# A change to a kernel

A Trainium2 kernel in raw Bass. Each change is traced through the code before it is run; then its result is given, and at the end why.

## The inputs

From the reference program:

~~~python
D_MODEL = 1024
BATCH = 1
SEQ = 256
DEPTH = 2
N_A_LAYERS = DEPTH // 2
N_B_LAYERS = DEPTH - N_A_LAYERS
RET_HEADS = 4
RET_QK_DIM = D_MODEL // RET_HEADS
RET_V_DIM = 2 * RET_QK_DIM
RET_CHUNK = 128
RET_THETA = 10000.0
RET_IN_WIDTH = 2 * RET_HEADS * RET_QK_DIM + 2 * RET_HEADS * RET_V_DIM
DIFF_HEADS = 8
DIFF_HEAD_DIM = D_MODEL // (2 * DIFF_HEADS)
DIFF_V_DIM = 2 * DIFF_HEAD_DIM
ROPE_THETA = 500000.0
ROPE_DIM = DIFF_HEAD_DIM // 4
Q_BLOCK = 128
PEER_HEADS = 8
PEER_N_KEYS = 128
PEER_N_EXPERTS = PEER_N_KEYS * PEER_N_KEYS
PEER_KEY_DIM = 256
PEER_TOPK = 16
PEER_CHUNK = 128
DN_ALPHA = (2 * DEPTH) ** 0.25
DN_BETA = (8 * DEPTH) ** -0.25
LN_EPS = 1e-5
CHUNK = 64
N_MIXERS = 2
N_MLA_LAYERS = (DEPTH + 1) // 2
N_FOX_LAYERS = DEPTH // 2
D_FF = 256 * ((8 * D_MODEL // 3 + 255) // 256)
PLE_DIM = 256
MLA_HEADS = 8
MLA_NOPE = 128
MLA_ROPE = 64
MLA_V = 128
MLA_Q_LORA = 256
MLA_KV_LORA = 128
ROPE_THETA_2 = 10000.0
FOX_HEADS = 8
FOX_HEAD_DIM = 128
IDX_DIM = 32
def setup_inputs(seed=0):
    out = dict(first_inputs(seed))
    for name, value in second_inputs(seed + 1).items():
        if name != "x":
            out[name + "_2"] = value
    for name, value in third_inputs(seed + 2).items():
        if name != "x":
            out[name + "_3"] = value
    return out
def setup_inputs(seed=0):
    import zlib
    import numpy as np
    out = dict(_drawn_inputs(seed))
    spreads = {}
    factors = {'diff_subln_g': 3.03,
     'mla_q_norm_2': 3.38,
     'mix_norm_3': 2.704,
     'conf_b_pw1_3': 3.858,
     'conf_conv_b_3': 4.665}
    for name, (base, spread) in spreads.items():
        noise = np.random.default_rng([zlib.crc32(name.encode()), seed]).standard_normal(out[name].shape)
        drawn = base * np.exp(spread * noise) if base else spread * noise
        out[name] = __import__('jax').numpy.asarray(drawn.astype(out[name].dtype))
    for name, factor in factors.items():
        out[name] = (out[name] * factor).astype(out[name].dtype)
    return out
~~~

## The kernel

This version passes the check below. Parts that the changes do not touch are left out, as marked.

~~~python
import math
from contextlib import ExitStack
import numpy as np
import concourse.bass as bass
from concourse import mybir
P = 128
SEQ = 256
TT = SEQ // P
D = 1024
KD = D // P
RING = 4
HIGHS = 3
LOWS = 2
PERIOD = 12
UNIT = 1024
PIECE = 512
D_FF = 2816
N_KEYS = 128
# ... lines 19 to 24 stand in the diff
LAM_INIT = 0.8 - 0.6 * math.exp(-0.3)
F32 = mybir.dt.float32
F32R = mybir.dt.float32r
U32 = mybir.dt.uint32
I32 = mybir.dt.int32
ACT = mybir.ActivationFunctionType
ALU = mybir.AluOpType
AX = mybir.AxisListType.X
def constant_tables():
# ... lines 34 to 60 left out
RESIDENT = ("ident", "iota", "causal", "upper", "ones", "cos_att", "sin_att", "cos_idx", "sin_idx", "inv_freq")
# ... lines 62 to 67 left out
class Counter:
    def __init__(self, sem):
        self.sem = sem
        self.planned = 0
    def reserve(self, n):
        base = self.planned
        self.planned += n
        return base
class Own:
    def __init__(self, eng, sem):
        self.eng, self.sem, self.n = eng, sem, 0
# ... lines 79 to 84 left out
class Core:
    def __init__(self, nc, ctx, dram):
        self.nc, self.ctx, self.dram = nc, ctx, dram
# ... lines 88 to 90 left out
        def sb(name, shape, dt=F32):
            return ctx.enter_context(nc.sbuf_tensor(name, shape, dt))
        self.x = sb("x", [P, TT, D])
        self.xT = (sb("xT_high", [P, KD, SEQ], F32R), sb("xT_low", [P, KD, SEQ], F32R))
        self.ring = sb("ring", [P, RING, UNIT])
        self.high = sb("high", [P, HIGHS, UNIT], F32R)
        self.low = sb("low", [P, LOWS, UNIT], F32R)
        self.arena = sb("arena", [P, 32768])
        self.scratch = sb("scratch", [P, 3 * SEQ + 512])
        self.tables = {}
        tables = constant_tables()
        tables = {name: tables[name] for name in RESIDENT}
        self.n_const = sum(v.shape[1] for v in tables.values())
        self.const = sb("const", [P, self.n_const])
        at = 0
# ... lines 106 to 110 left out
        at = 0
# ... lines 112 to 115 left out
        self.activated = sb("activated", [P, 2, SEQ])
        self.hidden = (sb("hidden_high", [P, 2, SEQ], F32R), sb("hidden_low", [P, 2, SEQ], F32R))
        self.small = sb("small", [P, 256])
# ... lines 119 to 124 left out
        self.acc = ctx.enter_context(nc.psum_tensor("acc", [P, TT, 1024], F32))
        self.bank = ctx.enter_context(nc.psum_tensor("bank", [P, 4, 512], F32))
# ... lines 127 to 129 left out
        self.units_multiplied = self.sem("units_multiplied")
        self.stage_done = self.sem("stage_done")
    def sem(self, name):
        return self.ctx.enter_context(self.nc.semaphore(name))
    def counter(self, name):
        if name not in self.counters:
            self.counters[name] = Counter(self.sem(name))
        return self.counters[name]
    def at(self, off, *dims):
        n = int(np.prod(dims))
        v = self.arena[:, off:off + n]
        return shaped(v, *dims)
    def rows_at(self, n):
        return self.arena[:, 30720 + n * D:30720 + (n + 1) * D]
    def round_unit(self, act, unit, i=0):
# ... lines 145 to 149 left out
    def take_remainder(self, eng, unit, i=0):
# ... lines 151 to 156 left out
    def unit_parts(self, unit, lo, hi):
        return self.high[:, unit % HIGHS, lo:hi], self.low[:, unit % LOWS, lo:hi]
    def take_units(self, n):
        u = self.units
        self.units += n
        return u
def shaped(v, *dims):
# ... lines 164 to 170 left out
    before, after = names[:axis - 1], names[axis - 1:]
# ... lines 172 to 176 left out
    shape = list(grown.shape)
    shape[axis] = n
    return grown.to_broadcast(shape)
def parts(pair, *cut):
    return tuple(v[cut] for v in pair)
def product(pe, out, lhsT, rhs, start, stop):
    pe.matmul(out, lhsT[0], rhs[0], start=start, stop=False)
    pe.matmul(out, lhsT[0], rhs[1], start=False, stop=False)
    return pe.matmul(out, lhsT[1], rhs[0], start=False, stop=stop)
class Stage:
    def __init__(self, core):
        self.core = core
        self.index = len(core.stages)
        core.stages.append(self)
        self.plan()
    def plan(self):
        pass
    def enter(self, eng):
        if self.index:
            eng.wait_ge(self.core.stage_done, self.index)
    def tensor(self, pe):
        pass
    def vector(self, dve, own):
        pass
    def scalar(self, act, own):
        pass
    def gpsimd(self, pool, own):
        pass
    def ready(self, pe, unit, i=0):
        pe.wait_ge(self.core.unit_ready[unit % LOWS], i * (PERIOD // LOWS) + unit // LOWS + 1)
    def round_next(self, act, n, i=0):
        self.core.round_unit(act, n + HIGHS, i)
    def remainder_next(self, dve, n, i=0):
        self.core.take_remainder(dve, n + LOWS, i)
    def weights_end(self):
        return self.unit0 + self.unit_count
    def last_remainders(self, pool, first):
        for unit in range(first, self.weights_end() + LOWS):
# ... lines 215 to 224 left out
        for unit in range(HIGHS):
            c.round_unit(act, unit)
    def gpsimd(self, pool, own):
        for unit in range(LOWS):
            self.core.take_remainder(pool, unit)
class Fetch(Stage):
    def __init__(self, core, dst, src):
        self.dst, self.src = dst, src
        super().__init__(core)
    def plan(self):
        self.loaded = self.core.counter("fetched")
        self.loaded0 = self.loaded.reserve(16)
    def gpsimd(self, pool, own):
        self.enter(pool)
        pool.dma_start(self.dst, self.src).then_inc(self.loaded.sem, 16)
    def vector(self, dve, own):
        self.enter(dve)
        dve.wait_ge(self.loaded.sem, self.loaded0 + 16)
        dve.tensor_copy(self.core.small[:, 0:1], self.core.const[:, 0:1]).then_inc(self.core.stage_done, 1)
class Transpose(Stage):
    def __init__(self, core, src, dst, chunks, gain=None):
        self.src, self.dst, self.chunks, self.gain = src, dst, chunks, gain
        super().__init__(core)
    def plan(self):
        self.groups = [(t, c0, min(4, self.chunks - c0)) for t in range(TT) for c0 in range(0, self.chunks, 4)]
        self.turned = self.core.counter("tile_transposed")
        self.turned0 = self.turned.reserve(len(self.groups))
        self.plan_copies()
# ... lines 253 to 279 left out
    def __init__(self, core, src, chunks=KD, gain=None, at=0, held=28672):
        self.held = core.at(held, 4, 512)
        super().__init__(core, src, parts(core.xT, slice(None), slice(at, at + chunks)), chunks, gain)
# ... lines 283 to 287 left out
        self.rounded = self.core.counter("transpose_rounded")
        self.rounded0 = self.rounded.reserve(n)
# ... lines 290 to 322 left out
    def __init__(self, core, src, at):
        self.src, self.dst = src, parts(core.xT, slice(None), slice(at, at + src.shape[1]))
        super().__init__(core)
    def plan(self):
        self.rounded = self.core.counter("operand_rounded")
        self.rounded0 = self.rounded.reserve(1)
    def scalar(self, act, own):
        self.enter(act)
        act.activation(self.dst[0], self.src, ACT.Copy).then_inc(self.rounded.sem, 1)
    def vector(self, dve, own):
        self.enter(dve)
        dve.wait_ge(self.rounded.sem, self.rounded0 + 1)
        dve.tensor_tensor(self.dst[1], self.src, self.dst[0].bitcast(F32), ALU.subtract).then_inc(
            self.core.stage_done, 1)
class Norm(Stage):
    def __init__(self, core, entries, kind, eps, rows=()):
        self.entries, self.kind, self.eps, self.rows = entries, kind, eps, rows
        super().__init__(core)
# ... lines 341 to 355 left out
    def scalar(self, act, own):
        c, n = self.core, len(self.entries)
        self.enter(act)
        act.wait_ge(self.measured.sem, self.measured0 + 1)
        act.activation(c.root[:, 0:n], c.power[:, 0:n], ACT.Sqrt).then_inc(self.rooted.sem, 1)
    def vector(self, dve, own):
# ... lines 362 to 391 left out
        if self.rows:
# ... lines 393 to 396 left out
            for k in range(len(self.rows)):
                row = c.rows_at(k)
                for e, (_, dst) in enumerate(self.entries):
                    last = dve.tensor_tensor(dst, dst, row, ALU.add if k else ALU.mult)
# ... lines 401 to 410 left out
class TokenMajor(Stage):
    engine = "scalar"
    def __init__(self, core, lhs, kc, widths):
        self.lhs, self.kc, self.widths = lhs, kc, widths
        super().__init__(core)
    def plan(self):
        c = self.core
        self.blocks = len(self.widths)
        self.unit_count = -(-self.kc * self.blocks // 2)
        self.unit0 = c.take_units(self.unit_count)
# ... lines 421 to 424 left out
    def tensor(self, pe):
# ... lines 426 to 428 left out
        for b, width in enumerate(self.widths):
            if b >= 2:
                pe.wait_ge(self.freed.sem, self.freed0 + b - 1)
            for k in range(self.kc):
# ... lines 433 to 437 left out
                for t in range(TT):
                    mm = product(pe, c.acc[:, t, (b % 2) * PIECE:(b % 2) * PIECE + width],
# ... lines 440 to 443 left out
    def evacuate(self, eng, own, b):
        c, width = self.core, self.widths[b]
        for t in range(TT):
            got = c.acc[:, t, (b % 2) * PIECE:(b % 2) * PIECE + width]
# ... lines 448 to 453 left out
        for unit in range(self.unit0, self.weights_end()):
# ... lines 455 to 463 left out
        for unit in range(self.unit0, self.weights_end()):
# ... lines 465 to 470 left out
    def gpsimd(self, pool, own):
        self.last_remainders(pool, max(self.weights_end(), self.unit0 + LOWS))
class Project(TokenMajor):
    def __init__(self, core, lhs, kc, widths, dst, funcs=None):
        self.dst = dst
        self.funcs = funcs or [ACT.Copy] * len(widths)
        super().__init__(core, lhs, kc, widths)
    def keep(self, act, own, b, t, got):
        return act.activation(self.dst[:, t, b * PIECE:b * PIECE + got.shape[-1]], got, self.funcs[b])
class AddTo(TokenMajor):
    engine = "vector"
    def __init__(self, core, lhs, kc, x_scale=1.0):
        self.x_scale = x_scale
        super().__init__(core, lhs, kc, [PIECE] * (D // PIECE))
    def keep(self, dve, own, b, t, got):
        x = self.core.x[:, t, b * PIECE:(b + 1) * PIECE]
        return dve.scalar_tensor_tensor(x, x, self.x_scale, got, ALU.mult, ALU.add)
class GatedAdd(TokenMajor):
    engine = "vector"
    def __init__(self, core, lhs, kc, gate, product):
        self.gate, self.product = gate, product
        super().__init__(core, lhs, kc, [PIECE] * (D // PIECE))
    def keep(self, dve, own, b, t, got):
# ... lines 494 to 498 left out
class FeatureMajor(Stage):
    def __init__(self, core, rhs, kc, chunks, dst, scales=None):
        self.rhs, self.kc, self.chunks, self.dst = rhs, kc, chunks, dst
        self.scales = scales or [1.0] * chunks
        super().__init__(core)
    def plan(self):
        c = self.core
        self.unit_count = -(-self.kc * self.chunks // 8)
        self.unit0 = c.take_units(self.unit_count)
# ... lines 508 to 511 left out
    def tensor(self, pe):
# ... lines 513 to 515 left out
        for j in range(self.chunks):
            if j >= self.slots:
                pe.wait_ge(self.freed.sem, self.freed0 + j - self.slots + 1)
            for k in range(self.kc):
# ... lines 520 to 523 left out
                mm = product(pe, self.slot(j), c.unit_parts(unit, (f % 8) * P, (f % 8 + 1) * P),
                             parts(self.rhs, slice(None), k), start=(k == 0), stop=(k == self.kc - 1))
                if f % 8 == 7 or f == pieces - 1:
                    mm.then_inc(c.units_multiplied, 1)
# ... lines 528 to 533 left out
    def scalar(self, act, own):
        c = self.core
        self.enter(act)
        for unit in range(self.unit0, self.weights_end()):
            if unit < self.weights_end() - 1:
                self.round_next(act, unit)
            for j in range(self.chunks):
                if self.last_unit(j) == unit:
                    act.wait_ge(c.units_multiplied, unit + 1)
                    act.activation(self.dst[:, j, :], self.slot(j), ACT.Copy, scale=self.scales[j]).then_inc(
                        c.stage_done if j == self.chunks - 1 else self.freed.sem, 1)
        self.round_next(act, self.weights_end() - 1)
    def vector(self, dve, own):
        self.enter(dve)
        for unit in range(self.unit0, self.weights_end() - LOWS):
            self.remainder_next(dve, unit)
# ... lines 550 to 557 stand in the diff
        c = self.core
        self.per = self.firsts + 1
        self.unit_count = self.per * self.chunks
        self.unit0 = c.take_units(self.unit_count)
        self.body = PERIOD // self.per
        assert (self.chunks - 2) % self.body == 0 and self.body % 2 == 0
        self.activated = c.counter("chunk_activated")
        self.activated0 = self.activated.reserve(self.chunks)
        self.multiplied = c.counter("hidden_multiplied")
        self.multiplied0 = self.multiplied.reserve(self.chunks)
        self.rounded = c.counter("hidden_rounded")
        self.rounded0 = self.rounded.reserve(self.chunks)
        self.hidden = c.counter("hidden_ready")
        self.hidden0 = self.hidden.reserve(self.chunks)
# ... lines 572 to 577 left out
    def tensor(self, pe):
        core = self.core
        self.enter(pe)
        def first_products(c, i=0):
            for a in range(self.firsts):
                unit = self.first_unit(c) + a
                self.ready(pe, unit, i)
                for k in range(KD):
                    mm = product(pe, self.first_bank(c, a), core.unit_parts(unit, k * P, (k + 1) * P),
                                 parts(core.xT, slice(None), k), start=(k == 0), stop=(k == KD - 1))
                mm.then_inc(core.units_multiplied, 1)
        def last_product(c, i=0):
            pe.wait_ge(self.hidden.sem, i * self.body + self.hidden0 + c + 1)
            unit = self.last_unit(c)
            self.ready(pe, unit, i)
            for t in range(TT):
                for h in range(2):
# ... lines 595 to 601 stand in the diff
        last_product(0)
        with pe.Fori(0, (self.chunks - 2) // self.body) as i:
            for c in range(1, 1 + self.body):
                first_products(c + 1, i)
                last_product(c, i)
        last_product(self.chunks - 1)
    def scalar(self, act, own):
        core = self.core
        self.enter(act)
        def firsts(c, i=0, steady=True):
            unit = self.first_unit(c)
            self.round_next(act, unit, i)
            act.wait_ge(core.units_multiplied, i * PERIOD + unit + 1)
            if steady:
                act.wait_ge(self.hidden.sem, i * self.body + self.hidden0 + c - 1)
            act.activation(core.activated[:, c % 2, :], self.first_bank(c, 0), self.func).then_inc(self.activated.sem, 1)
            for a in range(1, self.firsts):
                self.round_next(act, unit + a, i)
        firsts(0, steady=False)
        firsts(1, steady=False)
# ... lines 622 to 627 left out
    def vector(self, dve, own):
        core = self.core
        self.enter(dve)
        def hide(c, i=0, steady=True):
            unit = self.first_unit(c)
            dve.wait_ge(self.activated.sem, i * self.body + self.activated0 + c + 1)
            if self.gates is None:
                dve.wait_ge(core.units_multiplied, i * PERIOD + unit + 2)
# ... lines 636 to 638 left out
            value = core.activated[:, c % 2, :]
            dve.tensor_tensor(value, value, other, ALU.mult).then_inc(self.multiplied.sem, 1)
            dve.wait_ge(self.multiplied.sem, i * self.body + self.multiplied0 + c + 1)
            if steady:
                dve.wait_ge(core.units_multiplied, i * PERIOD + self.last_unit(c - 2) + 1)
            high, low = parts(core.hidden, slice(None), c % 2)
            dve.tensor_copy(high, value).then_inc(self.rounded.sem, 1)
            dve.wait_ge(self.rounded.sem, i * self.body + self.rounded0 + c + 1)
            dve.tensor_tensor(low, value, high.bitcast(F32), ALU.subtract).then_inc(self.hidden.sem, 1)
        def firsts(c, i=0, steady=True):
# ... lines 649 to 651 left out
        firsts(0, steady=False)
        firsts(1, steady=False)
# ... lines 654 to 658 left out
        dve.wait_ge(core.units_multiplied, self.last_unit(self.chunks - 1) + 1)
        for t in range(TT):
            x = core.x[:, t, :]
            if self.out_scale != 1.0:
                last = dve.scalar_tensor_tensor(x, core.acc[:, t, :], self.out_scale, x, ALU.mult, ALU.add)
            else:
                last = dve.scalar_tensor_tensor(x, x, self.x_scale, core.acc[:, t, :], ALU.mult, ALU.add)
            if t < TT - 1:
                own.step(last)
        last.then_inc(core.stage_done, 1)
    def gpsimd(self, pool, own):
        self.last_remainders(pool, self.weights_end() + 1)
class KeyScores(Stage):
    def __init__(self, core, queries, subkeys, src, scores):
        self.queries, self.subkeys, self.src, self.scores = queries, subkeys, src, scores
        super().__init__(core)
    def plan(self):
# ... lines 676 to 680 left out
        self.kept = c.counter("key_scores_kept")
        self.kept0 = self.kept.reserve(7)
    def gpsimd(self, pool, own):
        pool.wait_ge(self.core.stage_done, self.index - 1)
        pool.dma_start(self.subkeys, self.src).then_inc(self.loaded.sem, 16)
    def tensor(self, pe):
# ... lines 687 to 689 left out
        for g in range(8):
            t, q = g // 4, g % 4
            if g >= 4:
                pe.wait_ge(self.kept.sem, self.kept0 + g - 3)
            for j in range(4):
                mm = pe.matmul(c.bank[:, q, j * P:(j + 1) * P], self.queries[:, 4 * q + j, t * P:(t + 1) * P],
                               self.subkeys[:, 4 * q + j, :], start=True, stop=True)
            mm.then_inc(self.scored.sem, 1)
    def scalar(self, act, own):
        c = self.core
        self.enter(act)
        for g in range(8):
            t, q = g // 4, g % 4
            act.wait_ge(self.scored.sem, self.scored0 + g + 1)
# ... lines 704 to 711 stand in the diff
        self.shifted = c.counter("gates_shifted")
# ... lines 713 to 731 stand in the diff
        self.part = take(2, rows // 2, n)
        self.shift = take(rows // 2, n)
        self.gate = take(rows // 2, n)
        self.total = take(1, rows // 2)
        self.inverse = take(1, rows // 2)
    def top16(self, dve, own, values, rest, best, best_at, rows):
        for r in range(rows):
            own.step(dve.max(best[:, r, 0:8], values[:, r, :]))
        own.settle()
# ... lines 741 to 750 left out
    def vector(self, dve, own):
# ... lines 752 to 755 left out
        keys = self.keys.rearrange("p t h s n -> p (t h) s n")
# ... lines 757 to 762 left out
        dve.tensor_tensor(self.shift, self.top, self.top[:, :, 0:1].to_broadcast([P, groups, n]),
                          ALU.subtract).then_inc(self.shifted.sem, 1)
# ... lines 765 to 772 left out
        iota = c.tables["iota"][:, 0:n]
        for s in range(2):
            own.step(dve.tensor_tensor(hit, spread(self.part[:, s, :, :], 3, n),
                                       spread(spread(iota, 1, n), 1, groups), ALU.is_equal))
            own.settle()
            own.step(dve.tensor_tensor(hit, hit, spread(keys[:, :, s, :], 2, n), ALU.mult))
            own.settle()
            for t in range(TT):
                g = slice(t * PEER_HEADS, (t + 1) * PEER_HEADS)
                own.step(dve.tensor_reduce(self.routes[:, t, 1 + s, :].rearrange("p (g r) -> p g r", r=n),
# ... lines 783 to 788 stand in the diff
        own.settle()
        for t in range(TT):
            g = slice(t * PEER_HEADS, (t + 1) * PEER_HEADS)
            last = dve.tensor_tensor(self.routes[:, t, 0, :].rearrange("p (g r) -> p g r", r=n), self.gate[:, g, :],
                                     spread(self.inverse[:, 0, g], 2, n), ALU.mult)
# ... lines 794 to 859 stand in the diff
        super().__init__(core)
    def plan(self):
        self.turned = self.core.counter("second_tile_rotated")
        self.turned0 = self.turned.reserve(1)
    def part(self, eng, own, t, at):
        r = self.r
        done = []
        for view in self.views:
            heads = view.shape[2]
            one, two = view[:, t, :, 0:r], view[:, t, :, r:2 * r]
# ... lines 870 to 880 left out
    def gpsimd(self, pool, own):
        self.enter(pool)
        size = sum(4 * v.shape[2] * self.r for v in self.views)
        self.part(pool, own, 1, self.products + size).then_inc(self.turned.sem, 1)
    def vector(self, dve, own):
# ... lines 886 to 888 left out
        dve.tensor_copy(self.core.small[:, 0:1], self.core.const[:, 0:1]).then_inc(self.core.stage_done, 1)
class RetentionScores(Stage):
    HEADS, VD = 4, 512
    def __init__(self, core, qT, kT, v, decay, y, held):
        self.qT, self.kT, self.v, self.decay, self.y, self.held = qT, kT, v, decay, y, held
        super().__init__(core)
    def plan(self):
# ... lines 896 to 902 left out
        self.kept = c.counter("head_kept")
        self.kept0 = self.kept.reserve(self.HEADS - 1)
    BLOCKS = ((0, 0), (0, 1), (1, 1))
    def tensor(self, pe):
        c = self.core
        self.enter(pe)
        def score(h):
            if h >= 2:
                pe.wait_ge(self.decayed.sem, self.decayed0 + h - 1)
            for n, (j, i) in enumerate(self.BLOCKS):
                for k in range(2):
                    mm = pe.matmul(c.bank[:, h % 2, n * P:(n + 1) * P], self.kT[:, 2 * h + k, j * P:(j + 1) * P],
                                   self.qT[:, 2 * h + k, i * P:(i + 1) * P], start=(k == 0), stop=(k == 1))
            mm.then_inc(self.scored.sem, 1)
        def mix(h):
            pe.wait_ge(self.decayed.sem, self.decayed0 + h + 1)
            if h >= 1:
                pe.wait_ge(self.kept.sem, self.kept0 + h)
            for n, (j, i) in enumerate(self.BLOCKS):
                mm = pe.matmul(c.bank[:, 2 + i, :], self.held[:, h % 2, n * P:(n + 1) * P],
# ... lines 923 to 947 left out
class Multiply(Stage):
    def __init__(self, core, out, a, b):
        self.out, self.a, self.b = out, a, b
        super().__init__(core)
    def plan(self):
        self.second = self.core.counter("second_tile_multiplied")
        self.second0 = self.second.reserve(1)
    def gpsimd(self, pool, own):
        self.enter(pool)
        pool.tensor_tensor(self.out[:, 1], self.a[:, 1], self.b[:, 1], ALU.mult).then_inc(self.second.sem, 1)
# ... lines 958 to 962 left out
class Attention(Stage):
    HEADS = 8
    SPANS = ((0, P), (P, 3 * P))
    def __init__(self, core, terms, mask, scale, value, out, dv, scratch, maps=1, lam=None, row_add=None):
        self.terms, self.mask, self.scale, self.value, self.out, self.dv = terms, mask, scale, value, out, dv
        self.scratch, self.maps, self.lam, self.row_add = scratch, maps, lam, row_add
        super().__init__(core)
    def plan(self):
        c, n = self.core, self.HEADS
        self.marks = {}
        for name in ("scored", "maxed", "exped", "turned", "turned_kept", "mixed"):
            counter = c.counter("attention_" + name)
# ... lines 975 to 979 left out
        at = self.scratch
# ... lines 981 to 1117 left out
    def __init__(self, core, dst, copies):
        self.dst, self.copies = dst, copies
        super().__init__(core)
# ... lines 1121 to 1129 left out
    def __init__(self, core, neg_lam, gain, products):
        self.neg_lam, self.gain, self.products = neg_lam, gain, products
        super().__init__(core)
    def plan(self):
        c = self.core
        self.row = c.at(28928, 256)
        self.loaded, self.dotted, self.exped = (c.sem(n) for n in ("lambda_loaded", "lambda_dotted", "lambda_exped"))
# ... lines 1137 to 1162 left out
    def __init__(self, core, cos, sin, held):
        self.cos, self.sin, self.held = cos, sin, held
        super().__init__(core)
    def plan(self):
        c = self.core
        self.loaded, self.reduced = c.sem("positions_loaded"), c.sem("angles_reduced")
# ... lines 1169 to 1180 left out
        ang, turns, low, arg = (self.held[:, n, :] for n in range(4))
# ... lines 1182 to 1207 left out
    def __init__(self, core, cum, neg, pick, held):
        self.cum, self.neg, self.pick, self.held = cum, neg, pick, held
        super().__init__(core)
    def plan(self):
        c = self.core
        self.unit_count = 1
        self.unit0 = c.take_units(self.unit_count)
# ... lines 1215 to 1246 left out
        z, low, ln, logs = (self.held[:, n] for n in range(4))
# ... lines 1248 to 1271 left out
class SelectKeys(Stage):
    H = 8
    def __init__(self, core, qT, kT, w, mask, scratch):
        self.qT, self.kT, self.w, self.mask, self.scratch = qT, kT, w, mask, scratch
        super().__init__(core)
# ... lines 1277 to 1302 left out
    def vector(self, dve, own):
# ... lines 1304 to 1307 left out
        for h in range(self.H):
# ... lines 1309 to 1311 left out
            for i, (lo, hi) in enumerate(Attention.SPANS):
# ... lines 1313 to 1315 left out
                else:
                    last = dve.scalar_tensor_tensor(score, self.relu[:, h % 2, lo:hi], w, score, ALU.mult, ALU.add)
# ... lines 1318 to 1335 left out
class ShortConv(Stage):
    CH, TAPS = 4, 3
    def __init__(self, core, bcu, padded, held, out):
        self.bcu, self.padded, self.held, self.out = bcu, padded, held, out
        super().__init__(core)
# ... lines 1341 to 1357 left out
class GluConv(Stage):
    TAPS, MINE = 31, 5
    def __init__(self, core, ag, sig, padded, products, out):
        self.ag, self.sig, self.padded, self.products, self.out = ag, sig, padded, products, out
        super().__init__(core)
# ... lines 1363 to 1367 left out
    def scalar(self, act, own):
# ... lines 1369 to 1378 left out
        def multiply(n, i=0, steady=True):
# ... lines 1380 to 1383 left out
            act.activation(self.products[:, slot, ch, :], self.padded[:, self.MINE + ch, bass.ds(tap, SEQ)], ACT.Copy,
                           scale=c.col["conf_conv"][:, bass.ds(tap + (self.MINE + ch) * self.TAPS, 1)]).then_inc(
# ... lines 1386 to 1415 left out
    def gpsimd(self, pool, own):
        c, theirs = self.core, KD - self.MINE
        self.enter(pool)
        def add(n, i=0, first=False):
# ... lines 1420 to 1423 left out
            acc = self.out[:, self.MINE + ch, :]
# ... lines 1425 to 1430 left out
class TransposeSwish(Transpose):
    def __init__(self, core, src, held, gain, bias):
        self.bias = bias
        super().__init__(core, src, held, KD, gain)
    def plan_copies(self):
        assert len(self.groups) <= 4
        self.swished, self.rounded = self.core.sem("swish_ready"), self.core.sem("swish_rounded")
# ... lines 1438 to 1449 left out
    def vector(self, dve, own):
        self.enter(dve)
        high, low = self.core.xT
        for g, (t, c0, n) in enumerate(self.groups):
# ... lines 1454 to 1457 left out
            last = dve.tensor_tensor(low[cut], self.dst[cut], high[cut].bitcast(F32), ALU.subtract)
# ... lines 1459 to 1461 left out
class BackTranspose(Stage):
    def __init__(self, core, src, dst):
        self.src, self.dst = src, dst
        super().__init__(core)
    def plan(self):
        self.turned = self.core.counter("tile_transposed")
        self.turned0 = self.turned.reserve(4)
# ... lines 1469 to 1477 left out
    def vector(self, dve, own):
# ... lines 1479 to 1486 left out
        last.then_inc(c.stage_done, 1)
class AddRow(Stage):
    def __init__(self, core, row):
        self.row = row
        super().__init__(core)
    def plan(self):
        self.loaded = self.core.counter("rows_loaded")
        self.loaded0 = self.loaded.reserve(16)
    def gpsimd(self, pool, own):
        c = self.core
        self.enter(pool)
        pool.dma_start(c.rows_at(0), c.dram["rows"][self.row:self.row + 1, :].to_broadcast([P, D])).then_inc(
            self.loaded.sem, 16)
    def vector(self, dve, own):
# ... lines 1501 to 1504 left out
        dve.tensor_tensor(c.x[:, 1, :], c.x[:, 1, :], c.rows_at(0), ALU.add).then_inc(c.stage_done, 1)
class Store(Stage):
    def scalar(self, act, own):
# ... lines 1508 to 1510 left out
        act.dma_start(c.dram["out"].rearrange("(t p) d -> p t d", p=P), c.x[:, :, :]).then_inc(stored, 16)
# ... lines 1512 to 1514 left out
def post_norm(c, layer, which):
    n = 2 * layer + which
    Norm(c, rows_of(c), "ln", 1e-5, rows=(ROWS["ln_g"] + n, ROWS["ln_b"] + n))
    TransposeSplit(c, c.x)
def pre_norm(c, gain):
    y = c.at(26624, TT, D)
    Norm(c, [(c.x[:, t, :], y[:, t, :]) for t in range(TT)], "rms", 1e-6)
    TransposeSplit(c, y, gain=gain)
def peer(c, layer):
# ... lines 1524 to 1537 stand in the diff
def heads(v, n):
    return v.rearrange("p t (h d) -> p t h d", h=n)
def at_tile(ap):
    return lambda i: ap[:, i * P:(i + 1) * P]
def first_block(c):
    TransposeSplit(c, c.x)
    retention(c)
    post_norm(c, 0, 0)
    peer(c, 0)
# ... lines 1547 to 1551 left out
def retention(c):
    proj = c.at(0, TT, 6144)
    tables = c.at(30720, 2048)
# ... lines 1555 to 1591 left out
def second_block(c):
    for layer in range(2):
# ... lines 1594 to 1598 left out
        gate, gated, pT = c.at(0, TT, D), c.at(2048, TT, D), c.at(4096, 2, SEQ)
# ... lines 1600 to 1604 left out
def mla(c):
    low = c.at(0, TT, 512)
# ... lines 1607 to 1650 left out
    for layer in range(2):
# ... lines 1652 to 1691 left out
def build(nc, dram, plan=None):
    with ExitStack() as ctx:
# ... lines 1694 to 1706 left out
        def _(sp):
            def load(unit, i=0):
                if unit >= RING:
                    sp.wait_ge(c.unit_ready[unit % LOWS], i * (RING // LOWS) + (unit - RING) // LOWS + 1)
# ... lines 1711 to 1747 left out
def standing_units(w):
    k, n = w.shape
    chunks = -(-n // P)
# ... lines 1751 to 1755 left out
    return pieces.reshape(-1, 8, P, P).transpose(0, 2, 1, 3).reshape(-1, P, UNIT)
def loop_units(firsts, last):
    n = len(last)
    out = [f[0] for f in firsts]
    for c in range(n):
        if c + 1 < n:
            out += [f[c + 1] for f in firsts]
        out.append(last[c])
    return np.stack(out)
# ... lines 1765 to 1771 stand in the diff
    yield moving_units(i["ret_w_in"][0])
    yield moving_units(i["ret_w_out"][0][:D])
    yield moving_units(i["ret_w_out"][0][D:])
    yield from peer_units(i["peer_w_q"][0], i["peer_u"][0], i["peer_v"][0])
    yield moving_units(i["diff_w_q"][0])
    yield moving_units(i["kv_w"])
    yield moving_units(i["diff_w_out"][0])
    yield from peer_units(i["peer_w_q"][1], i["peer_u"][1], i["peer_v"][1])
    for layer in range(2):
# ... lines 1781 to 1800 left out
    for layer in range(2):
        gate, up, down = (i[f"ffn_w_{n}_3"][layer] for n in ("gate", "up", "down"))
# ... lines 1803 to 1830 left out
def arrays_of(i):
    tables = constant_tables()
# ... lines 1833 to 1843 left out
def kernel(**inputs):
# ... lines 1845 to 1848 left out
    dram = {n.removesuffix("_dram"): nc.dram_tensor(n, a.shape, mybir.dt.from_np(a.dtype), kind="ExternalInput").ap()
            for n, a in arrays.items()}
    dram["out"] = nc.dram_tensor("out_dram", (SEQ, D), F32, kind="ExternalOutput").ap()
# ... lines 1852 to 1855 left out
~~~

## The check

Each version is built for the chip and then run in the instruction-level simulator with its race detector on. The run must end, and the outputs must be finite and agree with the reference within bounds. A version can fail by a data race, a semaphore race, a deadlock, NaN or inf, wrong values, a read of memory that it has not written, or a refusal by the build. The simulator fills memory that was never written with NaN and refuses most reads of bytes that still belong to an earlier tile.

## Change 1, to the kernel above

~~~diff
--- before.py
+++ after.py
@@ -19,6 +19,7 @@
 TOPK = 16
 PEER_HEADS = 8
 DSA_TOPK = 64
+AHEAD = 3 * PERIOD
 NEG = -1.0e30
 MARK = -3.0e38
 DN_ALPHA = 4.0 ** 0.25
@@ -550,8 +551,8 @@
     def gpsimd(self, pool, own):
         self.last_remainders(pool, max(self.weights_end(), self.unit0 + LOWS))
 class ExpertLoop(Stage):
-    def __init__(self, core, chunks, firsts, func, x_scale, out_scale, gates=None):
-        self.chunks, self.firsts, self.func = chunks, firsts, func
+    def __init__(self, core, chunks, firsts, func, x_scale, out_scale, gates=None, begun=False):
+        self.chunks, self.firsts, self.func, self.begun = chunks, firsts, func, begun
         self.x_scale, self.out_scale, self.gates = x_scale, out_scale, gates
         super().__init__(core)
     def plan(self):
@@ -595,7 +596,7 @@
                     mm = product(pe, core.acc[:, t, h * PIECE:(h + 1) * PIECE],
                                  parts(core.hidden, slice(None), c % 2, slice(t * P, (t + 1) * P)),
                                  core.unit_parts(unit, h * PIECE, (h + 1) * PIECE),
-                                 start=(c == 0), stop=(c == self.chunks - 1))
+                                 start=(c == 0 and not self.begun), stop=(c == self.chunks - 1))
             mm.then_inc(core.units_multiplied, 1)
         first_products(0)
         first_products(1)
@@ -704,8 +705,8 @@
             act.activation(self.scores[:, t, 4 * q:4 * q + 4, :], shaped(c.bank[:, q, :], 4, P), ACT.Copy).then_inc(
                 c.stage_done if g == 7 else self.kept.sem, 1)
 class Route(Stage):
-    def __init__(self, core, scores, routes, scratch):
-        self.scores, self.routes, self.scratch = scores, routes, scratch
+    def __init__(self, core, scores, routes, scratch, store):
+        self.scores, self.routes, self.scratch, self.store = scores, routes, scratch, store
         super().__init__(core)
     def plan(self):
         c = self.core
@@ -713,19 +714,23 @@
         self.shifted0 = self.shifted.reserve(1)
         self.exped = c.counter("gates_exponentiated")
         self.exped0 = self.exped.reserve(1)
+        self.unit_count = self.ahead = self.store.shape[1]
+        self.unit0 = c.take_units(self.unit_count)
+        self.activated = c.counter("chunk_activated")
+        self.activated0 = self.activated.reserve(self.ahead)
+        rows, n = 2 * 16, TOPK
+        self.rest = c.at(0, rows, P)
+        self.sums_rest = c.at(0, rows // 2, n * n)
         at = self.scratch
-        rows, n = 2 * 16, TOPK
         def take(*dims):
             nonlocal at
             v = c.at(at, *dims)
             at += int(np.prod(dims))
             return v
-        self.rest = take(rows, P)
         self.best = take(rows, n)
         self.best_at = take(rows, n).bitcast(U32)
         self.keys = take(TT, PEER_HEADS, 2, n)
         self.sums = take(rows // 2, n * n)
-        self.sums_rest = take(rows // 2, n * n)
         self.top = take(rows // 2, n)
         self.top_at = take(rows // 2, n).bitcast(U32)
         self.part_at = take(2, rows // 2 * n).bitcast(U32)
@@ -783,6 +788,7 @@
                                            hit[:, g, :, :], AX, ALU.add))
             own.settle()
         dve.wait_ge(self.exped.sem, self.exped0 + 1)
+        dve.wait_ge(self.activated.sem, self.activated0 + self.ahead)
         own.step(dve.tensor_reduce(self.total[:, 0, :], self.gate, AX, ALU.add))
         own.settle()
         own.step(dve.reciprocal(self.inverse[:, 0, :], self.total[:, 0, :]))
@@ -794,66 +800,187 @@
             if t < TT - 1:
                 own.step(last)
         last.then_inc(c.stage_done, 1)
-    def scalar(self, act, own):
+    def tensor(self, pe):
+        c = self.core
+        self.enter(pe)
+        def first_products(n, i=0, steady=True):
+            if steady:
+                pe.wait_ge(self.activated.sem, i * PERIOD + self.activated0 + n - 3)
+            unit = self.unit0 + n
+            self.ready(pe, unit, i)
+            for k in range(KD):
+                mm = product(pe, c.bank[:, n % 4, 0:SEQ], c.unit_parts(unit, k * P, (k + 1) * P),
+                             parts(c.xT, slice(None), k), start=(k == 0), stop=(k == KD - 1))
+            mm.then_inc(c.units_multiplied, 1)
+        for n in range(PERIOD):
+            first_products(n, steady=n >= 4)
+        with pe.Fori(0, self.ahead // PERIOD - 1) as i:
+            for n in range(PERIOD, 2 * PERIOD):
+                first_products(n, i)
+    def scalar(self, act, own):
+        c = self.core
         self.enter(act)
+        with act.Fori(0, self.ahead // PERIOD) as i:
+            for n in range(PERIOD):
+                unit = self.unit0 + n
+                self.round_next(act, unit, i)
+                act.wait_ge(c.units_multiplied, i * PERIOD + unit + 1)
+                act.activation(self.store[:, bass.ds(i * PERIOD + n, 1), :].rearrange("p one t -> p (one t)"),
+                               c.bank[:, n % 4, 0:SEQ], ACT.Gelu_apprx_tanh).then_inc(self.activated.sem, 1)
         act.wait_ge(self.shifted.sem, self.shifted0 + 1)
         act.activation(self.gate, self.shift, ACT.Exp).then_inc(self.exped.sem, 1)
+    def gpsimd(self, pool, own):
+        with pool.Fori(0, self.ahead // PERIOD) as i:
+            for n in range(PERIOD):
+                self.core.take_remainder(pool, self.unit0 + n + LOWS, i)
 class SpreadGates(Stage):
-    def __init__(self, core, routesT, onehots, gates):
-        self.routesT, self.onehots, self.gates = routesT, onehots, gates
-        super().__init__(core)
-    def plan(self):
-        c = self.core
-        self.ready = c.counter("onehots_ready")
-        self.ready0 = self.ready.reserve(SEQ)
-        self.placed = c.counter("tokens_placed")
-        self.placed0 = self.placed.reserve(SEQ)
+    BATCH = 4
+    BODY = 4
+    def __init__(self, core, routesT, onehots, gates, store):
+        self.routesT, self.onehots, self.gates, self.store = routesT, onehots, gates, store
+        super().__init__(core)
+    def plan(self):
+        c = self.core
+        self.batches = n = SEQ // self.BATCH
+        self.matched = c.counter("onehots_matched")
+        self.matched0 = self.matched.reserve(n)
+        self.gated = c.counter("onehots_gated")
+        self.gated0 = self.gated.reserve(n)
+        self.placed = c.counter("batches_placed")
+        self.placed0 = self.placed.reserve(n)
         self.kept = c.counter("gates_kept")
-        self.kept0 = self.kept.reserve(SEQ // 4 - 1)
-    def vector(self, dve, own):
-        c = self.core
-        self.enter(dve)
-        iota = c.tables["iota"]
-        def token(t, i=0, steady=True):
-            at = i * 8 + t
+        self.kept0 = self.kept.reserve(n)
+        self.applied = c.counter("gates_applied")
+        self.applied0 = self.applied.reserve(n - 1)
+    def vector(self, dve, own):
+        c, n = self.core, self.BATCH
+        self.enter(dve)
+        iota = spread(c.tables["iota"], 1, n)
+        def match(b, i=0, steady=True):
             if steady:
-                dve.wait_ge(self.placed.sem, i * 8 + self.placed0 + t - 3)
-            first, second = self.onehots[t % 4]
-            dve.tensor_scalar(first, iota, self.routesT[:, 1, bass.ds(at, 1)], self.routesT[:, 0, bass.ds(at, 1)],
-                              ALU.is_equal, ALU.mult)
-            dve.tensor_scalar(second, iota, self.routesT[:, 2, bass.ds(at, 1)], None,
-                              ALU.is_equal).then_inc(self.ready.sem, 1)
-        for t in range(8):
-            token(t, steady=t >= 4)
-        with dve.Fori(0, SEQ // 8 - 1) as i:
-            for t in range(8, 16):
-                token(t, i)
+                dve.wait_ge(self.placed.sem, i * self.BODY + self.placed0 + b - 1)
+            first, second = self.onehots[b % 2]
+            at = i * (self.BODY * n) + b * n
+            for key, out in ((1, first), (2, second)):
+                keys = self.routesT[:, key, bass.ds(at, n)]
+                last = dve.tensor_tensor(out, iota, spread(keys, 2, P), ALU.is_equal)
+            last.then_inc(self.matched.sem, 1)
+        def apply(b, i=0, sem=None):
+            dve.wait_ge(self.placed.sem, i * self.BODY + self.placed0 + b + 1)
+            value = self.store[:, :, bass.ds(i * (self.BODY * n) + b * n, n)]
+            got = c.bank[:, b % 4, :].rearrange("p (t k) -> p k t", t=n)[:, 0:AHEAD, :]
+            dve.tensor_tensor(value, value, got, ALU.mult).then_inc(sem or self.applied.sem, 1)
+        match(0, steady=False)
+        match(1, steady=False)
+        with dve.Fori(0, (self.batches - self.BODY) // self.BODY) as i:
+            for b in range(self.BODY):
+                match(b + 2, i)
+                apply(b, i)
+        for b in range(self.batches - self.BODY, self.batches):
+            if b + 2 < self.batches:
+                match(b + 2)
+            if b == self.batches - 1:
+                dve.wait_ge(self.kept.sem, self.kept0 + self.batches)
+            apply(b, sem=c.stage_done if b == self.batches - 1 else None)
     def tensor(self, pe):
-        c = self.core
+        c, n = self.core, self.BATCH
         self.enter(pe)
-        def token(t, i=0, steady=True):
-            if steady and t % 4 == 0:
-                pe.wait_ge(self.kept.sem, i * 2 + self.kept0 + t // 4 - 1)
-            pe.wait_ge(self.ready.sem, i * 8 + self.ready0 + t + 1)
-            first, second = self.onehots[t % 4]
-            pe.matmul(c.bank[:, t // 4 % 2, t % 4 * P:(t % 4 + 1) * P], first, second,
-                      start=True, stop=True).then_inc(self.placed.sem, 1)
-        for t in range(8):
-            token(t, steady=False)
-        with pe.Fori(0, SEQ // 8 - 1) as i:
-            for t in range(8, 16):
-                token(t, i)
-    def scalar(self, act, own):
-        c = self.core
+        def place(b, i=0, steady=True):
+            if steady:
+                pe.wait_ge(self.kept.sem, i * self.BODY + self.kept0 + b - 3)
+                pe.wait_ge(self.applied.sem, i * self.BODY + self.applied0 + b - 3)
+            pe.wait_ge(self.gated.sem, i * self.BODY + self.gated0 + b + 1)
+            first, second = self.onehots[b % 2]
+            for t in range(n):
+                mm = pe.matmul(c.bank[:, b % 4, t * P:(t + 1) * P], first[:, t, :], second[:, t, :].bitcast(F32),
+                               start=True, stop=True)
+            mm.then_inc(self.placed.sem, 1)
+        for b in range(self.BODY):
+            place(b, steady=False)
+        with pe.Fori(0, self.batches // self.BODY - 1) as i:
+            for b in range(self.BODY, 2 * self.BODY):
+                place(b, i)
+    def scalar(self, act, own):
+        c, n = self.core, self.BATCH
         self.enter(act)
-        def keep(g, i, at, sem):
-            act.wait_ge(self.placed.sem, i * 8 + self.placed0 + 4 * g + 4)
-            act.activation(self.gates[:, bass.ds(at, 4), :], shaped(c.bank[:, g % 2, :], 4, P), ACT.Copy).then_inc(sem, 1)
-        with act.Fori(0, SEQ // 8 - 1) as i:
-            keep(0, i, i * 8, self.kept.sem)
-            keep(1, i, i * 8 + 4, self.kept.sem)
-        keep(SEQ // 4 - 2, 0, SEQ - 8, self.kept.sem)
-        keep(SEQ // 4 - 1, 0, SEQ - 4, c.stage_done)
+        def gate(b, i=0):
+            act.wait_ge(self.matched.sem, i * self.BODY + self.matched0 + b + 1)
+            first = self.onehots[b % 2][0]
+            for t in range(n):
+                last = act.activation(first[:, t, :], first[:, t, :], ACT.Copy,
+                                      scale=self.routesT[:, 0, bass.ds(i * (self.BODY * n) + b * n + t, 1)])
+            last.then_inc(self.gated.sem, 1)
+        def keep(b, i=0):
+            act.wait_ge(self.placed.sem, i * self.BODY + self.placed0 + b + 1)
+            act.activation(self.gates[:, bass.ds(i * (self.BODY * n) + b * n, n), :],
+                           shaped(c.bank[:, b % 4, :], n, P)[:, :, AHEAD:], ACT.Copy).then_inc(self.kept.sem, 1)
+        gate(0)
+        with act.Fori(0, self.batches // self.BODY - 1) as i:
+            for b in range(self.BODY):
+                gate(b + 1, i)
+                keep(b, i)
+        for b in range(self.batches - self.BODY, self.batches):
+            if b + 1 < self.batches:
+                gate(b + 1)
+            keep(b)
+class StoredChunks(Stage):
+    def __init__(self, core, store):
+        self.store = store
+        super().__init__(core)
+    def plan(self):
+        c = self.core
+        self.unit_count = self.store.shape[1]
+        self.unit0 = c.take_units(self.unit_count)
+        self.rounded = c.counter("hidden_rounded")
+        self.rounded0 = self.rounded.reserve(self.unit_count)
+        self.hidden = c.counter("hidden_ready")
+        self.hidden0 = self.hidden.reserve(self.unit_count)
+    def tensor(self, pe):
+        core = self.core
+        self.enter(pe)
+        def last_product(c, i=0, start=False):
+            pe.wait_ge(self.hidden.sem, i * PERIOD + self.hidden0 + c + 1)
+            unit = self.unit0 + c
+            self.ready(pe, unit, i)
+            for t in range(TT):
+                for h in range(2):
+                    mm = product(pe, core.acc[:, t, h * PIECE:(h + 1) * PIECE],
+                                 parts(core.hidden, slice(None), c % 2, slice(t * P, (t + 1) * P)),
+                                 core.unit_parts(unit, h * PIECE, (h + 1) * PIECE), start=start, stop=False)
+            mm.then_inc(core.units_multiplied, 1)
+        for c in range(PERIOD):
+            last_product(c, start=(c == 0))
+        with pe.Fori(0, self.unit_count // PERIOD - 1) as i:
+            for c in range(PERIOD, 2 * PERIOD):
+                last_product(c, i)
+    def scalar(self, act, own):
+        self.enter(act)
+        with act.Fori(0, self.unit_count // PERIOD) as i:
+            for c in range(PERIOD):
+                self.round_next(act, self.unit0 + c, i)
+    def vector(self, dve, own):
+        core = self.core
+        self.enter(dve)
+        def hide(c, i=0, steady=True):
+            value = self.store[:, bass.ds(i * PERIOD + c, 1), :].rearrange("p one t -> p (one t)")
+            if steady:
+                dve.wait_ge(core.units_multiplied, i * PERIOD + self.unit0 + c - 1)
+            high, low = parts(core.hidden, slice(None), c % 2)
+            dve.tensor_copy(high, value).then_inc(self.rounded.sem, 1)
+            dve.wait_ge(self.rounded.sem, i * PERIOD + self.rounded0 + c + 1)
+            dve.tensor_tensor(low, value, high.bitcast(F32), ALU.subtract).then_inc(self.hidden.sem, 1)
+        hide(0, steady=False)
+        hide(1, steady=False)
+        with dve.Fori(0, self.unit_count // PERIOD - 1) as i:
+            for c in range(PERIOD):
+                hide(c + 2, i)
+                self.remainder_next(dve, self.unit0 + c, i)
+        for c in range(self.unit_count - PERIOD, self.unit_count):
+            if c + 2 < self.unit_count:
+                hide(c + 2)
+            self.remainder_next(dve, self.unit0 + c)
+        dve.wait_ge(core.units_multiplied, self.weights_end())
+        dve.tensor_copy(core.small[:, 0:1], core.const[:, 0:1]).then_inc(core.stage_done, 1)
 class Rotate(Stage):
     def __init__(self, core, views, r, cos, sin, products, split=None):
         self.views, self.r, self.cos, self.sin, self.products = views, r, cos, sin, products
@@ -1524,14 +1651,17 @@
     queries, scores = c.at(0, 16, SEQ), c.at(4096, TT, 16, P)
     routes = c.at(8192, TT, 3, P)
     FeatureMajor(c, c.xT, KD, 16, queries)
-    KeyScores(c, queries, c.at(30720, 16, P), c.dram["subkeysT"][layer], scores)
-    Route(c, scores, routes, 9216)
+    KeyScores(c, queries, c.at(20480, 16, P), c.dram["subkeysT"][layer], scores)
+    later = N_KEYS - AHEAD
+    gates, store = c.at(0, SEQ, later), c.at(SEQ * later, AHEAD, SEQ)
+    Route(c, scores, routes, 9216, store)
     routesT = shaped(c.scratch[:, 0:3 * SEQ], 3, SEQ)
     Transpose(c, routes.rearrange("p t s n -> p t (s n)"), routesT, 3)
-    gates = c.at(0, SEQ, N_KEYS)
-    spare = [c.activated[:, n, :] for n in range(2)] + [c.scratch[:, 768 + n * SEQ:768 + (n + 1) * SEQ] for n in range(2)]
-    SpreadGates(c, routesT, [(v[:, 0:P], v[:, P:2 * P]) for v in spare], gates)
-    ExpertLoop(c, N_KEYS, 1, ACT.Gelu_apprx_tanh, DN_ALPHA, 1.0, gates)
+    firsts = (c.activated.rearrange("p a t -> p (a t)"), c.scratch[:, 3 * SEQ:3 * SEQ + 512])
+    seconds = [v.rearrange("p a t -> p (a t)") for v in c.hidden]
+    SpreadGates(c, routesT, [(shaped(a, 4, P), shaped(b, 4, P)) for a, b in zip(firsts, seconds)], gates, store)
+    StoredChunks(c, store)
+    ExpertLoop(c, later, 1, ACT.Gelu_apprx_tanh, DN_ALPHA, 1.0, gates, begun=True)
 def swiglu(c, gain):
     pre_norm(c, gain)
     ExpertLoop(c, D_FF // P, 2, ACT.Silu, 1.0, 0.5)
@@ -1765,7 +1895,8 @@
 def peer_units(w_q, u, v):
     yield standing_units(w_q)
     first = u.reshape(N_KEYS, N_KEYS, KD, P).transpose(1, 3, 2, 0).reshape(N_KEYS, P, UNIT)
-    yield loop_units([first], v.reshape(N_KEYS, N_KEYS, D).transpose(1, 0, 2))
+    last = v.reshape(N_KEYS, N_KEYS, D).transpose(1, 0, 2)
+    yield np.concatenate([first[:AHEAD], last[:AHEAD], loop_units([first[AHEAD:]], last[AHEAD:])])
 def swiglu_units(gate, up, down):
     return loop_units([standing_units(gate), standing_units(up)], down.reshape(-1, P, D))
 def stream_of(i):
~~~

### Trace

1. Hunks.
- `AHEAD` = 36.
- `ExpertLoop` gains `begun`, which drops `start` on `acc`.
- `Route` takes 36 units, moves `rest` and `sums_rest` to arena 0, and gains PE, ScalarE and Pool loops on `bank[:, n % 4]`, `store` and `chunk_activated`.
- `SpreadGates` is rewritten in batches of 4 tokens: `matched`, `gated`, `placed`, `kept`, `applied`; banks `b % 4`; onehots `b % 2`.
- New `StoredChunks`: 36 units, writes `hidden` and `acc`.
- `peer`: subkeys at 20480, `gates` (256 x 92), `store`, onehots in `activated`, `scratch`, `hidden`.
- `peer_units`: order is 36 firsts, 36 lasts, then the loop.

2. Arena layout, in fp32 elements. `gates` is 0..23552; `store` is 23552..32768, the arena's end. Subkeys take 20480..22528, clear of both queries (0..4096) and scores (4096..8192). Route scratch from 9216: best 512, best_at 512, keys 512, sums 4096, top 256, top_at 256, part_at 512, part 512, shift 256, gate 256, total 16, inverse 16 = 7712, ending at 16928, below `store`. `rest` and `sums_rest` both alias 0..4096, the queries, which `KeyScores` has consumed. `rest` serves the first top16 and `sums_rest` the second, on one engine with `own.settle()`. The location of `hit` is in lines left out. The base `Transpose` writes `routesT` in `scratch`; its copies are left out too.

3. Loop counts. `ExpertLoop` with 92 chunks: per = 2, body = 6, (92-2) % 6 = 0; the assert holds. Units per PEER layer: 36 + 36 + 184 = 256, as before. Each new loop advances 12 units per trip, a multiple of RING, HIGHS and LOWS, so static slots stay valid.

4. Remainder chain. `FeatureMajor.gpsimd` covers `weights_end()` to `weights_end() + LOWS - 1`, which are Route's unit0 and unit0+1. Route's Pool loop covers unit0+2..unit0+37. `StoredChunks` (unit0 + 36) covers its own +2..+37 on VectorE. `round_next` covers +3 onward in each stage. No gap and no repeat. The waits inside `take_remainder` and `round_unit` are left out.

5. Route banks. PE at n = 4 waits `activated0 + 1`, the Gelu of chunk 0 in bank 0; at i = 1, n = 23 (chunk 35) it waits 12 + 20 = 32, the Gelu of chunk 31 in bank 3. ScalarE waits `units_multiplied >= unit + 1` before reading. PE enters after `KeyScores` ends. VectorE waits `activated0 + 36` before the final increment, so `store` is complete. ScalarE at chunk n does `round_next` for n+3 before Gelu n; slot (n+3) % 3 frees once product n is done, and PE n needs only Gelu n-4. No cycle.

6. SpreadGates onehots. `match(b)` waits `placed0 + b - 1`: place(b-2) has finished reading slot b % 2, and gate(b-2) precedes that through `gated`. `gate(b)` waits `matched0 + b + 1`; `last.then_inc` sits on the later VectorE instruction of a FIFO queue. `place(b)` waits `gated0 + b + 1`. Cycle test: VectorE order is match0, match1, match2 (needs place0), apply0, match3 (needs place1), apply1. ScalarE order is gate0, gate1, keep0, gate2, keep1. place4 needs keep0, apply0, gate4; gate4 needs match4, which needs place2. All resolve. Counts: matched 64, gated 64, placed 64, kept 64, applied 63, as reserved.

7. Bank reuse in SpreadGates. `place(b)` waits `kept0 + b - 3` and `applied0 + b - 3`, meaning keep(b-4) and apply(b-4) have both left bank b % 4. The write-after-read closes.

8. Two readers of one bank. `apply(b)` on VectorE reads `c.bank[:, b % 4, :]` columns t*128 + 0..35; `keep(b)` on ScalarE reads the same bank, columns t*128 + 36..127, all 128 partitions. Each waits only `placed0 + b + 1`. Is there any order between them? For b = 0: VectorE issues match2 (waits placed >= 1), then apply0. ScalarE issues gate1 and then keep0, released by the same increment. No wait of apply0 names `kept`; no wait of keep0 names `applied` or follows from it. In the other direction, gate(b+1) precedes keep(b) and needs match(b+1), which VectorE issues before apply(b-1), so it gives nothing on apply(b). Only b = 63 has `dve.wait_ge(self.kept.sem, self.kept0 + self.batches)`. The Trainium skill, page "PSUM — Partial Sum Buffer", states that two engines on one bank and quadrant collide, ScalarE read against VectorE read included and at disjoint columns too. Batches 0..62 thus carry an unordered pair of accesses on one bank. On the chip this is a conflict; whether the simulator's detector counts a read against a read by bank is not stated by the Trainium skill.

9. Operand legality. `second` lies in `hidden`, dtype F32R; VectorE writes `is_equal` results into it, as `dve.tensor_tensor(low, ...)` already writes an F32R output. The matmul reads it through `.bitcast(F32)`, so both operands are fp32; its values are 0 or 1, exact. `apply` has one PSUM input and an SBUF output. All SBUF inputs start at partition 0. `hidden` flattens to 512 = 4 x 128, as does `activated`.

10. Values. The matmul gives out[first key, t*128 + second key]. `got` rearranged to (k, t) and cut to k < 36 matches `store[:, chunk, token]`, with chunk as the second key and partition as the first, the layout of `first` in `peer_units`. `gates` keeps k = 36..127 as indices 0..91, matching `first[AHEAD:]`; the line picking `other` in `ExpertLoop` is left out. Successive `apply` calls write disjoint tokens of `store`.

11. StoredChunks. `hide(c)` waits `units_multiplied >= unit0 + c - 1`, product c-2 done, before reusing `hidden[c % 2]`. Loops give chunks 2..25, then 26..35: 36 in all. `start` is set at c = 0 on four separate banks of `acc`; `ExpertLoop` continues with `start` false, the written-bits still set, and nothing else writes `acc` between. The stage ends after `weights_end()` products, so `ExpertLoop`'s unsteady writes to `hidden` are safe. VectorE order hide(c+2), remainder(c+2): PE c needs hidden c and unit c, both issued earlier. No cycle.

12. Weighing. Counts, slots, layout and accumulation close. The one open point is step 8: VectorE and ScalarE read the same PSUM bank, released by one semaphore value, first at batch 0 of the first `SpreadGates`, with no wait between them. The forecast is a PSUM bank conflict reported as a race; a pass remains possible if the detector only tracks bytes and writes.

Verdict before the run: it fails with a data race (chance of passing: 42 in 100).

### Result

The version failed with a data race.

~~~text
PsumBankConflict: PSUM bank conflict (core 0): DVE READ(bank) and the earlier Activation READ(bank) both use PSUM bank 4, partitions 0-31, and nothing orders them: the earlier instruction is Activation instruction #243 and engine DVE is only synchronized with Activation instructions through #238.
Prior Instruction I-1270 : ACT Activation out=[dt.float32@arena_set:R[Activation_tmp_1268][[32768, 128], [1, 368]]] in=[dt.float32@bank_set+36:[[2048, 128], [128, 4], [1, 92]], 0, 1, 0] func=ActivationFunctionType.Copy  update:S[gates_kept]++1
Current Instruction I-5372 : DVE TensorTensor out=[dt.float32@arena_set:R[DVE_tmp_5377][[32768, 128], [256, 36], [1, 4]]] in=[dt.float32@arena_set:R[DVE_tmp_5377][[32768, 128], [256, 36], [1, 4]], dt.float32@bank_set:[[2048, 128], [1, 36], [128, 4]]] op=AluOpType.mult  update:S[gates_applied]++1
~~~

## Trying a fix

Step 8 found this fault: `keep` is Activation #243 (I-1270), `apply` is I-5372, both on PSUM bank 4. The synchronized #238 fits the last `gate(0)`, leaving #239 to #242 for `gate(1)`. `apply(b)` must also wait for `keep(b)` through `kept`.

~~~diff
--- before.py
+++ after.py
@@ -868,4 +868,5 @@
         def apply(b, i=0, sem=None):
             dve.wait_ge(self.placed.sem, i * self.BODY + self.placed0 + b + 1)
+            dve.wait_ge(self.kept.sem, i * self.BODY + self.kept0 + b + 1)
             value = self.store[:, :, bass.ds(i * (self.BODY * n) + b * n, n)]
             got = c.bank[:, b % 4, :].rearrange("p (t k) -> p k t", t=n)[:, 0:AHEAD, :]
@@ -880,6 +881,4 @@
             if b + 2 < self.batches:
                 match(b + 2)
-            if b == self.batches - 1:
-                dve.wait_ge(self.kept.sem, self.kept0 + self.batches)
             apply(b, sem=c.stage_done if b == self.batches - 1 else None)
     def tensor(self, pe):
~~~

Count `kept0 + b + 1` arrives only after `keep(b)`, so the two reads of each bank are ordered; at batch 63 it equals the removed wait. No cycle arises: `keep(b)` follows `gate(b + 1)`, whose `match(b + 1)` VectorE issues before `apply(b)`, and needs no `applied`. The 64 `kept` increments stay. The main risk is a fault hidden in `StoredChunks` or in the handover to `ExpertLoop`, whose helper waits are partly left out. Chance of passing: 80 in 100.

The patched version passed the check.

The run confirms that ordering `keep(b)` before `apply(b)` clears the conflict; the patched version was not run on a chip. The patch cures the fault. It gives up the overlap of the two reads of one batch, and `apply(b)` can no longer run beside `gate(b + 1)` either, which ScalarE issues before `keep(b)`. That `keep(b)` needs no `applied` holds only for its own waits: from batch 4 on, `place(b)` makes it follow `apply(b - 4)`, which VectorE issues before `apply(b)`, so there is still no cycle. The "must" in the cause is too strong: `keep` waiting for `apply` would order the pair as well. `apply`'s wait on `placed` and `place`'s wait on `kept` are now implied and could go.

## Why change 1 failed

The deciding rule is in the message and in the Trainium skill, page "PSUM — Partial Sum Buffer": two engines must not use one bank and quadrant at once, read against read and disjoint columns included. Before the change only ScalarE read these banks in this stage.

On a chip, that page gives `PSUM_COLLISION`, status 1004, and wrong read data whenever the two reads overlap in time (not run).

The trace in hindsight. Step 8 decided it, and it holds. The result settles the doubt left in steps 8 and 12: the detector counts a read against a read by bank and quadrant, at disjoint columns too. The patched version, which differs only in the waits before `apply`, also passes the rest of the check in the simulator. Step 2 (use of `rest` and `sums_rest`), step 4, step 5 ("frees once product n is done") and step 10 (choice of `other`) rested in part on left-out lines.

To carry over. When a change lets a second engine read or write a PSUM bank and quadrant, check that a wait, or a chain of waits, orders the two accesses in one direction or the other. A shared wait on the matmul does not order them, and disjoint columns in one bank and quadrant do not protect them.
